# A change to a kernel

A Trainium2 kernel in raw Bass. Each change is traced through the code before it is run; then its result is given, and at the end why.

## The inputs

From the reference program:

~~~python
D_MODEL = 1024
BATCH = 1
SEQ = 256
DEPTH = 2
MIX_W = 512
N_BRANCH = 4
POOL_WINDOWS = (2, 4, 8, 16)
POOL_GROUPS = 4
POOL_GW = MIX_W // POOL_GROUPS
ATT_HEADS = 8
ATT_KV_HEADS = 2
HEAD_DIM = 64
ROPE_DIM = HEAD_DIM // 4
ROPE_THETA = 500000.0
IDX_HEADS = 8
IDX_DIM = 32
IDX_ROPE_DIM = IDX_DIM // 4
TOPK_MAX = 256
Q_BLOCK = 128
CONV_KERNEL = 31
SSM_HEADS = 8
SSM_HEAD_DIM = 64
SSM_GROUPS = 2
SSM_STATE = 64
SSM_CONV = 4
SSM_XBC = MIX_W + 2 * SSM_GROUPS * SSM_STATE
SSM_CHUNK = 128
D_FF = 2816
N_EXPERTS = 8
TOP_K = 2
D_FF_EXPERT = 3584
N_DENSE = (DEPTH + 1) // 2
N_MOE = DEPTH // 2
NORM_EPS = 1e-6
SPLIT_SIZES = (MIX_W, ATT_HEADS * HEAD_DIM, 2 * ATT_KV_HEADS * HEAD_DIM, IDX_HEADS * IDX_DIM, IDX_DIM, IDX_HEADS,
               2 * MIX_W, MIX_W, SSM_XBC, SSM_HEADS, N_BRANCH * D_MODEL)
IN_W = sum(SPLIT_SIZES)
kernel_name = 'hybrid_pool_dsa_conformer_ssd_moe'
~~~

The reference program's inputs, by name, type and shape:

~~~text
x: float32 [1, 256, 1024]
norm_mix: float32 [2, 1024]
w_in: float32 [2, 1024, 7984]
pool_w: float32 [2, 4, 128, 128]
pool_scale: float32 [2, 512]
conv_dw: float32 [2, 31, 512]
conv_b: float32 [2, 512]
conv_ln_g: float32 [2, 512]
conv_ln_b: float32 [2, 512]
ssm_conv_w: float32 [2, 4, 768]
ssm_conv_b: float32 [2, 768]
ssm_dt_bias: float32 [2, 8]
ssm_a_log: float32 [2, 8]
ssm_d: float32 [2, 8]
ssm_norm: float32 [2, 512]
w_br: float32 [2, 4, 512, 1024]
w_out: float32 [2, 1024, 1024]
norm_ffn: float32 [2, 1024]
ffn_w_gate: float32 [1, 1024, 2816]
ffn_w_up: float32 [1, 1024, 2816]
ffn_w_down: float32 [1, 2816, 1024]
moe_router: float32 [1, 1024, 8]
moe_w_gate: float32 [1, 8, 1024, 3584]
moe_w_up: float32 [1, 8, 1024, 3584]
moe_w_down: float32 [1, 8, 3584, 1024]
final_norm: float32 [1024]
~~~

## The kernel

This version passes the check below. Parts that the changes do not touch are left out, as marked.

~~~python
import numpy as np
import concourse.bass as bass
from concourse import mybir
from contextlib import ExitStack
D = 1024
T = 256
NB = T // 128
KT = D // 128
MIX = 512
MG = MIX // 128
F_DENSE = 2816
F_EXP = 3584
# ... lines 13 to 40 left out
CHUNKS = [("a", 2, "A"), ("gt", 2, "A"), ("kiwi", 2, "A"), ("kvqi", 2, "A"), ("q", 2, "A"), ("pool", 2, "A"),
# ... lines 42 to 44 left out
          ("g1h0", 2, "A"), ("g1h1", 2, "A"), ("br1h0", 1, "D"), ("br1h1", 1, "D"),
# ... lines 46 to 60 left out
for _n, _w in (("ident", 128), ("tri", 128), ("ones", 128), ("strict", 128), ("rotq", 128), ("roti", 128),
# ... lines 62 to 70 left out
    PARAMS[_n] = (_c, _w)
    _c += _w
NPARAM = _c
A_P, A_YPAD, A_CACC, A_QK, A_IDX = 0, 2176, 3320, 4344, 5624
A_KI, A_V, A_UPAD, A_XBCP, A_XBC, A_Z, A_GATES = 6392, 6904, 7160, 8248, 9802, 11338, 12362
A_SCORE, A_MASK, A_MISC = 14410, 14794, 15178
A_END = 15178 + 400
A_RAW = 0
A_SG, A_HID = 3 * PANEL, 3 * PANEL + 1024
def build(nc, x_d, gains_d, consts_d, params_d, w_in, w_br, w_out, fg, fu, fd, mg, mu, md, out_d):
    f32, f32r, i32 = mybir.dt.float32, mybir.dt.float32r, mybir.dt.int32
    ALU, ACT, AX = mybir.AluOpType, mybir.ActivationFunctionType, mybir.AxisListType
    ctx = ExitStack()
    with ctx:
        def sb(name, shape, dt=f32):
            return ctx.enter_context(nc.sbuf_tensor(name, shape, dt))
        def sem(name):
            return ctx.enter_context(nc.semaphore(name))
        raw_ring = sb("raw_ring", [128, MRING * PANEL])
        hi_ring = sb("hi_ring", [128, HRING, PANEL], f32r)
        lo_ring = sb("lo_ring", [128, HRING, PANEL], f32r)
        x = sb("x", [128, NB, D])
        hT_hi = sb("hT_hi", [128, KT, T], f32r)
        hT_lo = sb("hT_lo", [128, KT, T], f32r)
        act_hi = sb("act_hi", [128, 2048], f32r)
        act_lo = sb("act_lo", [128, 2048], f32r)
        hid_hi = sb("hid_hi", [128, 2, STEP_F], f32r)
        hid_lo = sb("hid_lo", [128, 2, STEP_F], f32r)
        pick = sb("pick", [128, NB, 128], f32r)
        pickT = sb("pickT", [128, NB, 128], f32r)
        ident_r = sb("ident_r", [128, 128], f32r)
        rt_hi = sb("rt_hi", [128, 64], f32r)
        rt_lo = sb("rt_lo", [128, 64], f32r)
        consts = sb("consts", [128, NCONST])
        params = sb("params", [128, NPARAM])
        gain = sb("gain", [128, D])
        mrg = sb("mrg", [128, 2 * D])
        arena = sb("arena", [128, A_END])
        small = sb("small", [128, 64])
        meta = sb("meta", [1, 4], i32)
        pairs = [ctx.enter_context(nc.psum_tensor(f"pair{i}", [128, 1024], f32)) for i in range(2)]
        aux = ctx.enter_context(nc.psum_tensor("aux", [128, 2048], f32))
        def C(n):
            return consts[:, CONSTS[n][0]:CONSTS[n][0] + CONSTS[n][1]]
        def W(n, i=0, k=1):
            o = PARAMS[n][0]
            return params[:, o + i:o + i + k]
        def ar(o, n):
            return arena[:, o:o + n]
        def ar3(o, a, b):
            return arena[:, o:o + a * b].rearrange("p (a b) -> p a b", b=b)
        def raw(slot):
# ... lines 123 to 128 stand in the diff
        x_in, ident_in, const_in, param_in, gain_in, stored = sem("x_in"), sem("ident_in"), sem("const_in"), sem("param_in"), sem("gain_in"), sem("stored")
        hi_ready, lo_ready, panel_used = sem("hi_ready"), sem("lo_ready"), sem("panel_used")
        emptied = {"A": sem("emptied_by_act"), "D": sem("emptied_by_dve")}
        v_done, a_done = sem("v_done"), sem("a_done")
        names = ["squared", "meaned", "rooted", "normed", "turned", "hT_hi_done", "hT_lo_done",
                 "ki_turned", "ki_copied", "rotated", "roped", "k_swapped", "k_copied", "indexed", "relued", "scored",
                 "masked", "glued", "conved", "ln_summed", "centred", "ln_squared", "ln_varied", "ln_rooted",
                 "ln_scaled", "ln_sig", "pooled", "pool_mixed", "branch_f", "branch_hi", "branch_lo", "merged_done",
                 "merged_hi", "merged_lo", "logits_done", "logits_read", "negmax_done", "exped", "probs_done",
                 "probs_turned", "probs_copied", "attended", "att_copied", "xbc_sig", "xbc_done",
                 "dt_abs", "dt_exp", "dt_plus", "dt_ln", "dt_done", "a_exp", "xs_turned", "xd_done", "cb_done", "cbm_done",
                 "acol_done", "acol_read", "arow_done", "arow_read", "decay_exp", "mixm_done", "y_done", "y_read", "z_sig",
                 "gated", "rms_squared", "rms_summed", "rms_rooted", "merge_read", "out_read",
                 "gu_silu", "hid_done", "hid_hi_done", "hid_lo_done", "hid_turned", "down_done", "down_read",
                 "router_split", "routed_T", "routed_copied", "routed", "route_read", "route_exp", "masks_done", "counted", "tables_done", "pick_done",
                 "pick_turned", "pickT_done", "gathered", "hx_hi_done", "hx_lo_done", "oe_hi_done", "oe_lo_done",
                 "scattered", "x_added", "meta_done", "hN_hi_done", "hN_lo_done", "final_done", "ident_done", "pads_done",
                 "extra_done", "router_hi", "xbc_tap", "one_set", "z_done", "dense_added"]
        S = {n: sem(n) for n in names}
        block = ctx.enter_context(nc.Block())
        MIX_BASE = [0, MIX_PANELS + DENSE_PANELS]
        DENSE_BASE = MIX_PANELS
        EXP_BASE = MIX_BASE[1] + MIX_PANELS
        uses = [0] * FRING
        MSLOT = [[], []]
        DENSE_USE0, EXP_USE0 = None, None
        for L in range(2):
            for i in range(MIX_PANELS):
                s = i % MRING
                MSLOT[L].append((s, uses[s]))
                uses[s] += 1
            if L == 0:
                DENSE_USE0 = list(uses)
                for i in range(DENSE_PANELS):
                    uses[i % FRING] += 1
            else:
                EXP_USE0 = list(uses)
        MREADY = [{}, {}]
        last_user = {}
        def ev(L, name):
            who = CHUNKS[CH_INDEX[name]][2]
            n = sum(1 for c in CHUNKS[:CH_INDEX[name] + 1] if c[2] == who)
            return emptied[who], L * (N_EVA if who == "A" else N_EVD) + n
        def pair_of(name):
            return pairs[CH_INDEX[name] % 2]
        def used_after(L, name):
            return MIX_BASE[L] + CH_PANEL[name] + CHUNKS[CH_INDEX[name]][1]
        def pos_a(s):
            return 3 * s - 1 if not (isinstance(s, int) and s == 0) else 0
        def pos_d(s, n):
            return 3 * n - 1 if isinstance(s, int) and s == n - 1 else 3 * s + 4
        def ffn_span(n):
# ... lines 181 to 297 left out
        def _(act):
# ... lines 299 to 303 left out
            def to_hi(p, slot, use, cols, h=None):
# ... lines 305 to 307 left out
                nc.scalar.activation(hi_ring[:, h, 0:cols], raw(slot)[:, 0:cols], ACT.Copy).then_inc(hi_ready, 1)
# ... lines 309 to 324 left out
            def norm_hi(n):
                for j in range(4):
                    act.wait_ge(S["turned"], 4 * n + j + 1)
                    nc.scalar.activation(hT_hi[:, 2 * j:2 * j + 2, :].rearrange("p k t -> p (k t)"),
                                         aux[:, j * 512:(j + 1) * 512], ACT.Copy).then_inc(S["hT_hi_done"], 1)
            def mixer(L):
# ... lines 331 to 341 left out
                def evac(out, in_, func=ACT.Copy, scale=1.0, last=False):
# ... lines 343 to 352 left out
                if L == 0:
                    act.wait_ge(ident_in, 16)
                    nc.scalar.activation(ident_r[:, :], C("ident"), ACT.Copy).then_inc(S["ident_done"], 1)
                after("a")
                evac(ar(A_P, 1024), pair_of("a")[:, :], last=True)
                after("gt")
                evac(ar(A_P + 1024, 1024), pair_of("gt")[:, :], ACT.Sigmoid, last=True)
                after("kiwi")
                g = pair_of("kiwi")
                for b in range(NB):
                    evac(ar3(A_KI + b * 128, 4, 32), g[:, b * 40:b * 40 + 32].unsqueeze(1).broadcast_to([128, 4, 32]))
# ... lines 364 to 372 left out
                evac(ar3(A_UPAD, 4, PPAD + T)[:, :, PPAD:], pair_of("pool")[:, :].rearrange("p (g t) -> p g t", t=T), last=True)
                act.wait_ge(S["ki_turned"], L + 1)
                nc.scalar.activation(ar(A_IDX + 512, 256), aux[:, 0:256], ACT.Copy).then_inc(S["ki_copied"], 1)
                after("xbc0")
                evac(ar3(A_XBCP, 6, SPAD + T)[:, 0:4, SPAD:], pair_of("xbc0")[:, :].rearrange("p (g t) -> p g t", t=T), last=True)
                after("xbc1")
                g = pair_of("xbc1")
                evac(ar3(A_XBCP, 6, SPAD + T)[:, 4:6, SPAD:], g[:, 0:512].rearrange("p (g t) -> p g t", t=T))
# ... lines 381 to 385 left out
                    h = int(name[3])
                    evac(ar(A_GATES + h * 1024, 1024), pair_of(name)[:, :], ACT.Sigmoid, last=True)
                def branch_hi(i, src=A_UPAD):
                    nc.scalar.activation(act_hi[:, (i % 2) * 1024:(i % 2 + 1) * 1024], ar(src, 1024), ACT.Copy)\
                       .then_inc(S["branch_hi"], 1)
                def relu(b):
                    act.wait_ge(S["indexed"], 2 * L + b + 1)
                    if b == 0:
                        act.wait_ge(S["pooled"], L + 1)
                    else:
                        act.wait_ge(S["scored"], 2 * L + b)
                    w = 128 * (b + 1)
                    nc.scalar.activation(ar3(A_P, 8, w).rearrange("p (h j) w -> p j h w", j=4),
                                         aux[:, :].rearrange("p (j c) -> p j c", j=4)[:, :, 0:2 * w]
                                         .rearrange("p j (h w) -> p j h w", w=w), ACT.Relu).then_inc(S["relued"], 1)
                act.wait_ge(S["centred"], L + 1)
                nc.scalar.activation(ar(A_YPAD, 1024), ar(A_CACC, 1024), ACT.Square).then_inc(S["ln_squared"], 1)
                act.wait_ge(S["dt_abs"], L + 1)
                nc.scalar.activation(ar(A_MISC + 48, 16), ar(A_MISC + 48, 16), ACT.Exp, scale=-1.0).then_inc(S["dt_exp"], 1)
                nc.scalar.activation(ar(A_MISC + 112, 8), W("a_log", 0, 8), ACT.Exp).then_inc(S["a_exp"], 1)
                act.wait_ge(S["dt_plus"], L + 1)
                nc.scalar.activation(ar(A_MISC + 80, 16), ar(A_MISC + 64, 16), ACT.Ln).then_inc(S["dt_ln"], 1)
                after("z")
                evac(ar(A_Z, 1024), pair_of("z")[:, :], last=True)
                act.wait_ge(*ev(L, "lnvar"))
                nc.scalar.activation(ar(A_MISC + 128, T), ar(A_MISC + 128, T), ACT.Sqrt).then_inc(S["ln_rooted"], 1)
                hi_upto(CH_PANEL["g2h1"] + 1)
                act.wait_ge(S["ln_scaled"], L + 1)
                for g in range(MG):
                    ins = nc.scalar.activation(ar(A_YPAD + g * T, T), ar(A_CACC + g * T, T), ACT.Sigmoid,
                                               scale=W("ln_g", g), bias=W("ln_b", g))
                ins.then_inc(S["ln_sig"], 1)
                gate("g2h0")
                hi_upto(CH_PANEL["br2h1"])
                act.wait_ge(S["branch_f"], 2 * L + 1)
                branch_hi(0, A_CACC)
                act.wait_ge(S["k_swapped"], L + 1)
                nc.scalar.activation(ar(A_KI, 256), aux[:, 0:256], ACT.Copy).then_inc(S["k_copied"], 1)
                gate("g2h1")
                relu(0)
                act.wait_ge(S["pool_mixed"], L + 1)
                for g in range(MG):
                    ins = nc.scalar.activation(ar(A_UPAD + g * T, T), pair_of("pooly")[:, g * T:(g + 1) * T], ACT.Copy,
                                               scale=W("pool_scale", g))
                ins.then_inc(emptied["A"], 1)
                act.wait_ge(*ev(L, "pooly"))
                branch_hi(1)
                hi_upto(25)
                relu(1)
                hi_upto(26)
                def exps(u):
                    j, b = u % 4, u // 4
# ... lines 438 to 454 stand in the diff
                for u in range(8):
                    hi_upto(UNIT_PANEL + u + 2)
# ... lines 457 to 464 stand in the diff
                        gate("g0h1", "br2h1")
                    if u == 6:
                        gate("g1h0", "br0h0")
# ... lines 468 to 473 stand in the diff
                gate("g1h1", "br0h1")
                def decay(h):
                    act.wait_ge(S["arow_read"], 8 * L + h + 1)
                    e = A_YPAD + (h % 2) * 384
                    nc.scalar.activation(ar(e, 384), ar(e, 384), ACT.Exp).then_inc(S["decay_exp"], 1)
                for h in range(8):
                    if h % 2 == 0:
                        hi_upto(HEAD_PANEL + h // 2 + 3)
                    decay(h)
                gate("g3h0", "br1h0")
                hi_upto(CH_PANEL["br3h0"] + 1)
                act.wait_ge(S["gated"], L + 1)
                nc.scalar.activation(ar(A_P, 1024), ar(A_XBCP, 1024), ACT.Square).then_inc(S["rms_squared"], 1)
                act.wait_ge(*ev(L, "rmsum"))
                nc.scalar.activation(ar(A_MISC + 128, T), ar(A_MISC + 128, T), ACT.Sqrt).then_inc(S["rms_rooted"], 1)
                act.wait_ge(S["branch_f"], 2 * L + 2)
                branch_hi(3)
                gate("g3h1", "br1h1")
                hi_upto(CH_PANEL["out0"] + 1)
                for h in range(2):
                    hi_upto(CH_PANEL["out0"] + 2 + h)
                    act.wait_ge(*ev(L, f"br3h{h}"))
                    act.wait_ge(panel_used, used_after(L, f"br{BR_ORDER[2 + h]}h1"))
                    nc.scalar.activation(act_hi[:, h * 1024:(h + 1) * 1024], mrg[:, h * 1024:(h + 1) * 1024], ACT.Copy)\
                       .then_inc(S["merged_hi"], 1)
                hi_upto(MIX_PANELS)
            def ffn_stream(base, use0, n, silu, hid_hi_op, ahead=False, start=lambda: None, middle=lambda: None, last=lambda: None):
                def hi(c, i):
                    slot = c % FRING
                    to_hi(base + c + 6 * i, slot, use0(slot) + c // FRING + i, PANEL, (BASE_MOD[0] + c) % HRING)
                def step(s0, i):
                    silu(s0, i)
                    if s0 < n - 1:
                        hi(3 * s0 + 3, i)
                        if s0 == 1:
                            middle()
                        hid_hi_op(s0, i)
                        hi(3 * s0 + 4, i)
                        if s0 < n - 2:
                            hi(3 * s0 + 5, i)
                    else:
                        hi(3 * n - 1, i)
                        hid_hi_op(s0, i)
                        last()
                if not ahead:
                    hi(0, 0)
                    hi(1, 0)
                start()
                hi(2, 0)
                step(0, 0)
                step(1, 0)
                reps = ffn_span(n)
# ... lines 526 to 544 left out
            def dense_hid_hi(s0, i):
# ... lines 546 to 549 left out
                nc.scalar.activation(act_hi[:, o:o + 512], ar(A_HID + o, 512), ACT.Copy).then_inc(S["hid_hi_done"], 1)
# ... lines 551 to 554 left out
            nc.scalar.activation(rt_hi[:, :], W("router", 0, 64), ACT.Copy).then_inc(S["router_hi"], 1)
# ... lines 556 to 559 left out
            nc.scalar.activation(act_hi[:, :], mrg[:, :], ACT.Copy).then_inc(S["hN_hi_done"], 1)
            act.wait_ge(S["routed_T"], 1)
            nc.scalar.activation(arena[0:8, A_MISC:A_MISC + 256], aux[0:8, 1024:1280], ACT.Copy).then_inc(S["routed_copied"], 1)
            act.wait_ge(S["route_read"], 1)
            nc.scalar.activation(small[:, 12:14], small[:, 10:12], ACT.Exp).then_inc(S["route_exp"], 1)
            def hx_hi(j):
                act.wait_ge(S["gathered"], j + 1)
                nc.scalar.activation(hT_hi[:, 0:4, :].rearrange("p k t -> p (k t)"), aux[:, 1024:2048], ACT.Copy)\
                   .then_inc(S["hx_hi_done"], 1)
            def expert(j, first=False):
# ... lines 570 to 577 left out
                def hid_hi_op(s0, i):
# ... lines 579 to 581 left out
                    nc.scalar.activation(hid_hi[:, s0 % 2, :], pairs[s0 % 2][:, 512:512 + STEP_F], ACT.Copy)\
                       .then_inc(S["hid_hi_done"], 1)
                def pickT_copy():
                    act.wait_ge(S["pick_turned"], j + 1)
                    nc.scalar.activation(pickT[:, :, :].rearrange("p b t -> p (b t)"), aux[:, 1024:1280], ACT.Copy)\
# ... lines 587 to 589 left out
            def output_hi(j):
                act.wait_ge(panel_used, EXP_BASE + (j + 1) * EXP_PANELS)
                nc.scalar.activation(hT_hi[:, 4:8, :].rearrange("p k t -> p (k t)"), aux[:, 0:1024], ACT.Copy)\
# ... lines 593 to 611 left out
        def _(pe):
# ... lines 613 to 621 left out
            def norm(n):
                if n == 0:
                    pe.wait_ge(ident_in, 16)
                for b in range(NB):
                    pe.wait_ge(S["normed"], 2 * n + b + 1)
                    for k in range(KT):
                        ins = pe.transpose(aux[:, k * T + b * 128:k * T + (b + 1) * 128], hN[:, b, k * 128:(k + 1) * 128],
                                           C("ident"))
                        if b == NB - 1 and k % 2:
                            ins.then_inc(S["turned"], 1)
            def mixer(L):
# ... lines 633 to 653 left out
                def t_panel(name, kh, groups=4, width=512):
                    g = pair_of(name)
                    if kh == 0:
                        free(name)
                    if name == "a":
                        pe.wait_ge(S["hT_lo_done"], 8 * L + 2 * kh + 2)
                    def body(w):
                        for i in range(groups):
                            ins = t_block(g[:, i * T:(i + 1) * T], w, i * 128, kh, kh == 0 and i % 2 == 0)
                        if name == "xbc1":
                            for b in range(NB):
                                ins = n_block(g[:, 512 + b * 8:520 + b * 8], w, 256, 8, b, kh, kh == 0 and b == 0)
                        return ins
                    panel(width, body)
                def t_chunk(name, groups=4, width=512):
                    for kh in range(2):
                        t_panel(name, kh, groups, width)
# ... lines 671 to 693 left out
                for b in range(NB):
                    ins = pe.transpose(aux[:, b * 128:(b + 1) * 128], ar(A_KI + b * 128, 128), C("ident"))
# ... lines 696 to 701 left out
                for i in range(8):
                    src = ar(A_IDX + i * T, T) if i < 3 else ar(A_QK + (i - 3) * T, T)
                    ins = pe.matmul(aux[:, i * T:(i + 1) * T], C("roti") if i < 3 else C("rotq"), src, start=True, stop=True)
                ins.then_inc(S["rotated"], 1)
                t_chunk("xbc1", 2, 264)
                t_panel("z", 0)
                free("lnsum")
                pe.wait_ge(S["conved"], 4 * CONV_W * (L + 1))
                for g in range(MG):
                    ins = pe.matmul(pair_of("lnsum")[:, 0:T], C("ones"), ar(A_CACC + g * T, T), start=(g == 0), stop=(g == 3))
                ins.then_inc(S["ln_summed"], 1)
                t_panel("z", 1)
                free("lnvar")
                pe.wait_ge(S["ln_squared"], L + 1)
                for g in range(MG):
                    ins = pe.matmul(pair_of("lnvar")[:, 0:T], C("ones"), ar(A_YPAD + g * T, T), start=(g == 0), stop=(g == 3))
                ins.then_inc(S["ln_varied"], 1)
                t_chunk("g2h0")
                t_chunk("g2h1")
                pe.wait_ge(S["roped"], L + 1)
                pe.matmul(aux[:, 0:256], C("swap"), ar(A_QK + 1024, 256), start=True, stop=True).then_inc(S["k_swapped"], 1)
                def index(b):
                    w = 128 * (b + 1)
                    if b == 0:
                        pe.wait_ge(S["k_copied"], L + 1)
                    else:
                        pe.wait_ge(S["relued"], 2 * L + 1)
                    for h in range(8):
                        r = 32 * (h % 4)
                        ins = pe.matmul(aux[:, 512 * (h % 4) + (h // 4) * w:512 * (h % 4) + (h // 4 + 1) * w],
                                        arena[r:r + 32, A_IDX + (h // 4) * T + b * 128:A_IDX + (h // 4) * T + (b + 1) * 128],
                                        arena[r:r + 32, A_IDX + 512:A_IDX + 512 + w], start=True, stop=True)
                    ins.then_inc(S["indexed"], 1)
                index(0)
                free("pooly")
                pe.wait_ge(S["pooled"], L + 1)
                for g in range(MG):
                    o = A_UPAD + g * (PPAD + T) + PPAD
                    ins = pe.matmul(pair_of("pooly")[:, g * T:(g + 1) * T], W("pool_w", g * 128, 128), ar(o, T),
                                    start=True, stop=True)
                ins.then_inc(S["pool_mixed"], 1)
                def branch_panel(i, h):
                    name = f"br{BR_ORDER[i]}h{h}"
                    pe.wait_ge(S["branch_lo"], 4 * L + i + 1)
                    free(name)
                    def body(w):
                        for g in range(4):
                            for k in range(4):
                                o = (i % 2) * 1024 + k * T
                                ins = split_mm(pair_of(name)[:, g * T:(g + 1) * T],
                                               (w[0][:, k, g * 128:(g + 1) * 128], w[1][:, k, g * 128:(g + 1) * 128]),
                                               (act_hi[:, o:o + T], act_lo[:, o:o + T]), k == 0 and g % 2 == 0, k == 3)
                        return ins
                    panel(512, body)
                branch_panel(0, 0)
                index(1)
                branch_panel(0, 1)
                t_panel("g0h0", 0)
                def logits(u):
                    j, b = u % 4, u // 4
                    w = 128 * (b + 1)
                    pe.wait_ge(S["relued"], 2 * L + 2)
                    if u:
                        pe.wait_ge(S["logits_read"], 8 * L + u)
                    for r in range(2):
                        kv = j // 2
                        ko = A_QK + 1024 if kv == r else A_KI
                        ins = pe.matmul(aux[:, r * 512:r * 512 + w],
# ... lines 770 to 792 stand in the diff
                          lambda: branch_panel(1, 0), lambda: branch_panel(1, 1),
                          lambda: t_panel("g1h0", 0), lambda: t_panel("g1h0", 1), lambda: t_panel("g1h1", 0)]
# ... lines 795 to 807 stand in the diff
                    bT, cT = A_XBC + 4 * T, A_XBC + 5 * T
                    pe.matmul(aux[:, o:o + 256], arena[r:r + 64, bT:bT + 128], arena[r:r + 64, cT:cT + 256], start=True, stop=True)
# ... lines 810 to 816 stand in the diff
                pe.matmul(aux[:, 0:8], C("tri"), da[:, 0, :], start=True, stop=True)
                pe.matmul(aux[:, 8:16], C("ones"), da[:, 0, :], start=True, stop=False)
                pe.matmul(aux[:, 8:16], C("tri"), da[:, 1, :], start=False, stop=True).then_inc(S["acol_done"], 1)
                def arows(g):
                    if g == 0:
                        pe.wait_ge(S["acol_read"], L + 1)
                    else:
                        pe.wait_ge(S["arow_read"], 8 * L + 4)
                    for i in range(4):
                        h = 4 * g + i
                        o = i * 256
                        pe.matmul(aux[:, o:o + 256], da[:, 0, h:h + 1].broadcast_to([128, 128]),
                                  consts[:, CONSTS["tri"][0]:CONSTS["tri"][0] + 256], start=True, stop=False)
                        ins = pe.matmul(aux[:, o + 128:o + 256], da[:, 1, h:h + 1].broadcast_to([128, 128]), C("tri"),
                                        start=False, stop=True)
                    ins.then_inc(S["arow_done"], 1)
                def yhead(h):
                    pe.wait_ge(S["mixm_done"], 8 * L + h + 1)
                    if h == 0:
                        pe.wait_ge(S["cbm_done"], L + 1)
                    r, o = 64 * (h % 2), 1024 + (h // 2) * 256
                    m = A_P + 1024 + (h % 2) * 384
                    pe.matmul(aux[r:r + 64, o:o + 256], ar(A_P + h * 64, 64), ar(m, 256), start=True, stop=False)
                    ins = pe.matmul(aux[r:r + 64, o + 128:o + 256], ar(A_P + 512 + h * 64, 64), ar(m + 256, 128),
                                    start=False, stop=True)
                    ins.then_inc(S["y_done"], 1)
                arows(0)
                beside = [lambda: branch_panel(2, 0), lambda: branch_panel(2, 1), lambda: t_panel("g3h0", 0),
                          lambda: t_panel("g3h0", 1)]
                for k in range(4):
                    beside[k]()
                    if k == 1:
                        arows(1)
                    yhead(2 * k)
                    yhead(2 * k + 1)
                t_panel("g3h1", 0)
                free("rmsum")
                pe.wait_ge(S["rms_squared"], L + 1)
                for g in range(MG):
                    ins = pe.matmul(pair_of("rmsum")[:, 0:T], C("ones"), ar(A_P + g * T, T), start=(g == 0), stop=(g == 3))
                ins.then_inc(S["rms_summed"], 1)
                t_panel("g3h1", 1)
                branch_panel(3, 0)
                branch_panel(3, 1)
                for h in range(2):
                    name = f"out{h}"
                    free(name)
                    for kh in range(2):
                        pe.wait_ge(S["merged_lo"], 2 * L + kh + 1)
                        def body(w):
                            for b in range(NB):
                                for k in range(4):
# ... lines 869 to 940 left out
            for b in range(NB):
                ins = pe.transpose(aux[:, b * 8:b * 8 + 8], arena[0:8, A_MISC + b * 128:A_MISC + (b + 1) * 128],
                                   consts[0:8, CONSTS["ident"][0]:CONSTS["ident"][0] + 8])
# ... lines 944 to 946 left out
            pe.matmul(aux[:, 512:520], C("strict"), m0, start=True, stop=True)
            pe.matmul(aux[:, 520:528], C("ones"), m0, start=True, stop=False)
            pe.matmul(aux[:, 520:528], C("strict"), m1, start=False, stop=True)
            pe.matmul(aux[:, 528:536], C("ones"), m0, start=True, stop=False)
            pe.matmul(aux[:, 528:536], C("ones"), m1, start=False, stop=True).then_inc(S["counted"], 1)
# ... lines 952 to 959 left out
            def expert(j, first=False):
# ... lines 961 to 973 left out
                def turn(s0, i):
                    pe.wait_ge(S["hid_done"], d0 + s0 + 2 * i + 1)
                    for k in range(2):
                        ins = pe.transpose(pairs[s0 % 2][:, 512 + k * 128:640 + k * 128],
                                           ar(A_HID + (s0 % 2) * 512 + k * 128, 128), C("ident"))
# ... lines 979 to 1034 left out
        def _(dve):
# ... lines 1036 to 1061 left out
            def mixer(L, add_dense=None):
# ... lines 1063 to 1075 left out
                upad = ar3(A_UPAD, 4, PPAD + T)
                ypad = ar3(A_YPAD, 4, CPAD + T)
                xpad = ar3(A_XBCP, 6, SPAD + T)
# ... lines 1079 to 1087 left out
                link(nc.vector.tensor_tensor(ypad[:, :, CPAD:], ar3(A_P, 4, T), ar3(A_P + 1024, 4, T), ALU.mult))
                c0 = 4 * CONV_W * L
                for t in range(CONV_W):
                    for g in range(MG):
                        i = t * MG + g
                        src = ypad[:, g, t:t + T]
                        dst = ar(A_CACC + g * T, T)
# ... lines 1095 to 1106 left out
                cacc = ar3(A_CACC, 4, T)
# ... lines 1108 to 1111 left out
                link(nc.vector.tensor_tensor(ar3(A_MISC + 16, 2, 8), ar3(A_MISC + 16, 2, 8),
# ... lines 1113 to 1117 left out
                for o, n, rot, cs, sn in ((A_IDX, 3, 0, "cosi", "sini"), (A_QK, 5, 3 * T, "cosq", "sinq")):
                    v = ar3(o, n, T)
                    r = ar3(A_P, n, T)
                    link(nc.vector.tensor_tensor(r, aux[:, rot:rot + n * T].rearrange("p (n t) -> p n t", t=T),
                                                 C(sn).unsqueeze(1).broadcast_to([128, n, T]), ALU.mult))
                    link(nc.vector.tensor_tensor(v, v, C(cs).unsqueeze(1).broadcast_to([128, n, T]), ALU.mult))
# ... lines 1124 to 1141 left out
                s1, s2 = ar3(A_P, 4, PPAD + T), ar3(A_P + 4 * (PPAD + T), 4, PPAD + T)
                link(nc.vector.memset(ar(A_P, 8 * (PPAD + T)).rearrange("p (g t) -> p g t", t=PPAD + T)[:, :, 0:PPAD], 0.0))
# ... lines 1144 to 1164 left out
                for g in range(MG):
                    ins = nc.vector.tensor_scalar(ar(A_CACC + g * T, T), ar(A_CACC + g * T, T), W("ln_g", g), W("ln_b", g),
                                                  ALU.mult, ALU.add)
                link(ins)
                nc.vector.tensor_tensor(ar(A_CACC, 1024), ar(A_CACC, 1024), ar(A_YPAD, 1024), ALU.mult).then_inc(S["branch_f"], 1)
# ... lines 1170 to 1187 left out
                def score(b):
# ... lines 1189 to 1192 left out
                    for h in range(8):
                        ins = nc.vector.scalar_tensor_tensor(sc, ar(A_P + h * w, w), ar(A_MISC + 8 * b + h, 1),
# ... lines 1195 to 1202 left out
                    best = small[:, 16:24]
                    for _ in range(rounds):
                        link(nc.vector.max(best, sc))
                        link(nc.vector.match_replace(sc, best, sc, TAKEN))
                def topk_mask(b):
                    w = 128 * (b + 1)
                    mask = ar(A_MASK + 128 * b, w)
                    link(nc.vector.tensor_scalar(mask, ar(A_SCORE + 128 * b, w), TAKEN, None, ALU.is_equal))
                    link(nc.vector.tensor_tensor(mask[:, w - 128:w], mask[:, w - 128:w], C("causal"), ALU.mult))
                    link(nc.vector.tensor_scalar(mask, mask, 1.0, -FAR, ALU.subtract, ALU.mult))
                branch_lo(0, A_CACC)
                lo_upto(24)
                branch_lo(1)
                score(0)
                take(0, 2)
                merge(0, 0)
                lo_upto(25)
                take(0, TOPK // 8 - 2)
                topk_mask(0)
                merge(0, 1)
                lo_upto(26)
                def dt_finish():
                    dve.wait_ge(S["dt_plus"], L + 1)
                    link(nc.vector.tensor_scalar(mi(384), mi(64), 1.0, None, ALU.subtract))
                    dve.wait_ge(S["dt_ln"], L + 1)
                    link(nc.vector.tensor_scalar(mi(64), mi(384), 0.0, None, ALU.is_equal))
                    nc.vector.tensor_tensor(mi(80), mi(80), mi(64), ALU.add)
                    link(nc.vector.tensor_tensor(mi(384), mi(384), mi(64), ALU.add))
                    link(nc.vector.reciprocal(mi(384), mi(384)))
                    link(nc.vector.tensor_tensor(mi(80), mi(80), mi(384), ALU.mult))
                    link(nc.vector.tensor_tensor(mi(80), mi(80), mi(48), ALU.mult))
                    link(nc.vector.scalar_tensor_tensor(mi(16), mi(16), 0.0, mi(80), ALU.max, ALU.add))
                    dve.wait_ge(S["a_exp"], L + 1)
                    nc.vector.scalar_tensor_tensor(ar3(A_MISC + 32, 2, 8), ar3(A_MISC + 16, 2, 8), -1.0,
                                                   mi(112, 8).unsqueeze(1).broadcast_to([128, 2, 8]), ALU.mult, ALU.mult)\
                      .then_inc(S["dt_done"], 1)
                taps = [(t, g) for t in range(SSM_W) for g in range(6)]
                def ssm_taps(k):
                    for _ in range(k):
                        t, g = taps.pop(0)
                        src, dst = xpad[:, g, t:t + T], ar(A_XBC + g * T, T)
                        i = t * 6 + g
                        if t == 0:
                            ins = nc.vector.tensor_scalar(dst, src, W("ssm_w", g * SSM_W), W("ssm_b", g), ALU.mult, ALU.add)
                        else:
                            dve.wait_ge(S["xbc_tap"], 24 * L + i - 5)
                            ins = nc.vector.scalar_tensor_tensor(dst, src, W("ssm_w", g * SSM_W + t), dst, ALU.mult, ALU.add)
                        ins.then_inc(S["xbc_tap"], 1)
                for u in range(8):
                    j, b = u % 4, u // 4
                    w = 128 * (b + 1)
# ... lines 1254 to 1260 stand in the diff
                    dve.wait_ge(S["logits_read"], 8 * L + u + 1)
                    nc.vector.tensor_reduce(mi(96, 2), lg, AX.X, ALU.max, negate=True).then_inc(S["negmax_done"], 1)
                    if u < 6:
                        ssm_taps(4)
                    dve.wait_ge(S["exped"], 8 * L + u + 1)
                    link(nc.vector.reciprocal(mi(100, 2), mi(98, 2)))
                    nc.vector.tensor_tensor(pr, pr, mi(100, 2).unsqueeze(2).broadcast_to([128, 2, w]), ALU.mult)\
                      .then_inc(S["probs_done"], 1)
                    if u == 0:
                        score(1)
                    elif u < 4:
                        take(1, (3, 3, 2)[u - 1])
                        if u == 3:
                            topk_mask(1)
                    elif u < 6:
                        merge(1, u - 4)
                        if u == 5:
                            dt_finish()
                    elif u == 6:
                        dve.wait_ge(S["xbc_sig"], L + 1)
                        nc.vector.tensor_tensor(ar(A_XBC, 1536), ar(A_XBC, 1536), ar(A_P, 1536), ALU.mult).then_inc(S["xbc_done"], 1)
                lo_upto(HEAD_PANEL + 1)
                dve.wait_ge(S["xs_turned"], L + 1)
                for b in range(NB):
                    dst = ar3(A_P + b * 512, 8, 64)
                    ins = nc.vector.tensor_tensor(dst, aux[:, b * 512:(b + 1) * 512].rearrange("p (h d) -> p h d", d=64),
                                                  mi(16 + 8 * b, 8).unsqueeze(2).broadcast_to([128, 8, 64]), ALU.mult)
                ins.then_inc(S["xd_done"], 1)
                branch_lo(2)
                dve.wait_ge(S["cb_done"], L + 1)
                for g in range(2):
                    o, c = A_CACC + 384 * g, 1024 + 512 * g
                    nc.vector.tensor_tensor(ar(o, 128), aux[:, c:c + 128], C("tri"), ALU.mult)
                    nc.vector.tensor_copy(ar(o + 128, 128), aux[:, c + 128:c + 256])
                    ins = nc.vector.tensor_tensor(ar(o + 256, 128), aux[:, c + 256:c + 384], C("tri"), ALU.mult)
                ins.then_inc(S["cbm_done"], 1)
                dve.wait_ge(S["acol_done"], L + 1)
                nc.vector.tensor_copy(mi(64), aux[:, 0:16]).then_inc(S["acol_read"], 1)
                dve.wait_ge(S["acol_read"], L + 1)
                dve.wait_ge(S["cbm_done"], L + 1)
                def seg(h):
                    dve.wait_ge(S["arow_done"], 2 * L + h // 4 + 1)
                    if h >= 2:
                        dve.wait_ge(S["mixm_done"], 8 * L + h - 1)
                    e, o = A_YPAD + (h % 2) * 384, (h % 4) * 256
                    nc.vector.tensor_scalar(ar(e, 256), aux[:, o:o + 256], mi(64 + h, 1), 0.0, ALU.subtract, ALU.min)
                    nc.vector.tensor_scalar(ar(e + 256, 128), aux[:, o + 128:o + 256], mi(72 + h, 1), 0.0, ALU.subtract,
                                            ALU.min).then_inc(S["arow_read"], 1)
                def mixm(h):
                    dve.wait_ge(S["decay_exp"], 8 * L + h + 1)
                    if h >= 2:
                        dve.wait_ge(S["y_done"], 8 * L + h - 1)
                    e, q = A_YPAD + (h % 2) * 384, A_P + 1024 + (h % 2) * 384
                    nc.vector.tensor_tensor(ar(q, 384), ar(e, 384), ar(A_CACC + 384 * (h // 4), 384), ALU.mult)\
# ... lines 1315 to 1329 left out
                y = ar3(A_XBCP, 4, T)
# ... lines 1331 to 1434 left out
            mask, lgt, oh0, key, oh1, l2 = (ar3(R + 16 * k, 2, 8) for k in range(6))
            comb_t = ar3(R + 96, 2, SLOTS)
            pos_t = ar3(R + 96 + 2 * SLOTS, 2, SLOTS)
            p1 = ar3(R + 96 + 4 * SLOTS, 2, 8)
# ... lines 1439 to 1441 left out
            tmp = ar3(R + 224, 2, 8)
            rev = C("rev8").unsqueeze(1).broadcast_to([128, 2, 8])
            def make_pick(j):
                for b in range(NB):
                    ins = nc.vector.tensor_scalar(pick[:, b, :], C("iota"), arena[:, bass.ds(R + 96 + 2 * SLOTS + b * SLOTS + j, 1)],
# ... lines 1447 to 1481 left out
            for r in range(EXTRA):
# ... lines 1483 to 1491 left out
                link(nc.vector.tensor_tensor(tmp[:, 0, :], sel, C("iota8"), ALU.mult))
# ... lines 1493 to 1549 left out
def constants():
# ... lines 1551 to 1554 left out
    put("ident", np.eye(128))
# ... lines 1556 to 1589 left out
    for L in range(2):
# ... lines 1591 to 1609 left out
~~~

## The check

Each version is built for the chip and then run in the instruction-level simulator with its race detector on. The run must end, and the outputs must be finite and agree with the reference within bounds. A version can fail by a data race, a semaphore race, a deadlock, NaN or inf, wrong values, a read of memory that it has not written, or a refusal by the build. The simulator fills memory that was never written with NaN and refuses most reads of bytes that still belong to an earlier tile.

## Change 1, to the kernel above

~~~diff
--- before.py
+++ after.py
@@ -123,6 +123,8 @@
             if slot < MRING:
                 return raw_ring[:, slot * PANEL:(slot + 1) * PANEL]
             return arena[:, A_RAW + (slot - MRING) * PANEL:A_RAW + (slot - MRING + 1) * PANEL]
+        PROBS = (A_CACC + 512, A_P + 1536)
+        PROBS_T = (A_YPAD, A_YPAD + 512)
         hN = mrg[:, :].rearrange("p (b d) -> p b d", b=NB)
         merged = mrg[:, :].rearrange("p (g t) -> p g t", t=T)
         raw_in = [sem(f"raw_in{i}") for i in range(FRING)]
@@ -438,17 +440,19 @@
                     w = 128 * (b + 1)
                     act.wait_ge(S["negmax_done"], 8 * L + u + 1)
                     for r in range(2):
-                        ins = nc.scalar.activation(ar(A_CACC + 512 + r * 256, w), ar(A_CACC + r * 256, w), ACT.Exp,
+                        ins = nc.scalar.activation(ar(PROBS[u % 2] + r * 256, w), ar(A_CACC + r * 256, w), ACT.Exp,
                                                    bias=ar(A_MISC + 96 + r, 1), accum_out=ar(A_MISC + 98 + r, 1))
                     ins.then_inc(S["exped"], 1)
                 def probs_out(u):
                     j, b = u % 4, u // 4
                     act.wait_ge(S["probs_turned"], 8 * L + u + 1)
+                    if u > 1:
+                        act.wait_ge(S["attended"], 8 * L + u - 1)
                     n = 2 * (b + 1) * 128
-                    nc.scalar.activation(ar(A_YPAD, n), aux[:, 1024:1024 + n], ACT.Copy).then_inc(S["probs_copied"], 1)
+                    nc.scalar.activation(ar(PROBS_T[u % 2], n), aux[:, 1024:1024 + n], ACT.Copy).then_inc(S["probs_copied"], 1)
                 def att_out(u):
                     j, b = u % 4, u // 4
-                    act.wait_ge(S["attended"], 8 * L + u + 1)
+                    act.wait_ge(S["attended"], 8 * L + max(u + 1, 8 if u == 6 else 0))
                     nc.scalar.activation(ar(A_UPAD + j * T + b * 128, 128), aux[:, 1536 + j * 128:1664 + j * 128], ACT.Copy)\
                        .then_inc(S["att_copied"], 1)
                 act.wait_ge(S["branch_lo"], 4 * L + 2)
@@ -457,8 +461,9 @@
                     exps(u)
                     hi_upto(UNIT_PANEL + u + 3)
                     if u:
-                        att_out(u - 1)
-                    probs_out(u)
+                        probs_out(u - 1)
+                    if u > 1:
+                        att_out(u - 2)
                     if u == 0:
                         gate("g0h0", "br2h0")
                     if u == 2:
@@ -468,6 +473,8 @@
                         act.wait_ge(S["xbc_tap"], 24 * (L + 1))
                         nc.scalar.activation(ar(A_P, 1536), ar(A_XBC, 1536), ACT.Sigmoid).then_inc(S["xbc_sig"], 1)
                         nc.scalar.activation(ar(A_XBCP, 1024), ar(A_Z, 1024), ACT.Sigmoid).then_inc(S["z_sig"], 1)
+                probs_out(7)
+                att_out(6)
                 att_out(7)
                 act.wait_ge(S["att_copied"], 8 * (L + 1))
                 branch_hi(2)
@@ -770,23 +777,28 @@
                                         arena[64 * r:64 * r + 64, A_QK + j * T + b * 128:A_QK + j * T + (b + 1) * 128],
                                         arena[64 * r:64 * r + 64, ko:ko + w], start=True, stop=True)
                     ins.then_inc(S["logits_done"], 1)
+                def turn_probs(u):
+                    j, b = u % 4, u // 4
+                    nb = b + 1
+                    pe.wait_ge(S["probs_done"], 8 * L + u + 1)
+                    if u:
+                        pe.wait_ge(S["probs_copied"], 8 * L + u)
+                    for r in range(2):
+                        for s in range(nb):
+                            o = 1024 + (r * nb + s) * 128
+                            ins = pe.transpose(aux[:, o:o + 128], ar(PROBS[u % 2] + r * 256 + s * 128, 128), C("ident"))
+                    ins.then_inc(S["probs_turned"], 1)
                 def attend(u):
                     j, b = u % 4, u // 4
                     nb = b + 1
-                    pe.wait_ge(S["probs_done"], 8 * L + u + 1)
-                    for r in range(2):
-                        for s in range(nb):
-                            o = 1024 + (r * nb + s) * 128
-                            ins = pe.transpose(aux[:, o:o + 128], ar(A_CACC + 512 + r * 256 + s * 128, 128), C("ident"))
-                    ins.then_inc(S["probs_turned"], 1)
                     pe.wait_ge(S["probs_copied"], 8 * L + u + 1)
-                    if b:
-                        pe.wait_ge(S["att_copied"], 8 * L + j + 1)
+                    if u:
+                        pe.wait_ge(S["att_copied"], 8 * L + min(u, 6))
                     o = 1536 + j * 128
                     for r in range(2):
                         for s in range(nb):
                             v = ar(A_V + s * 128 + (j // 2) * 64, 64)
-                            ins = pe.matmul(aux[64 * r:64 * r + 64, o:o + 128], v, ar(A_YPAD + (r * nb + s) * 128, 128),
+                            ins = pe.matmul(aux[64 * r:64 * r + 64, o:o + 128], v, ar(PROBS_T[u % 2] + (r * nb + s) * 128, 128),
                                             start=(s == 0), stop=(s == nb - 1))
                     ins.then_inc(S["attended"], 1)
                 beside = [lambda: t_panel("g0h0", 1), lambda: t_panel("g0h1", 0), lambda: t_panel("g0h1", 1),
@@ -795,13 +807,21 @@
                 for u in range(8):
                     logits(u)
                     beside[u]()
-                    attend(u)
+                    if u:
+                        turn_probs(u - 1)
+                    if u > 1:
+                        attend(u - 2)
                 pe.wait_ge(S["xbc_done"], L + 1)
+                pe.wait_ge(S["logits_read"], 8 * (L + 1))
                 for b in range(NB):
                     for g in range(MG):
                         ins = pe.transpose(aux[:, b * 512 + g * 128:b * 512 + (g + 1) * 128],
                                            ar(A_XBC + g * T + b * 128, 128), C("ident"))
                 ins.then_inc(S["xs_turned"], 1)
+                t_panel("g1h1", 1)
+                turn_probs(7)
+                attend(6)
+                attend(7)
                 pe.wait_ge(S["att_copied"], 8 * (L + 1))
                 for g in range(2):
                     r, o = 64 * g, 1024 + 512 * g
@@ -810,7 +830,6 @@
                     ins = pe.matmul(aux[:, o + 256:o + 384], arena[r:r + 64, bT + 128:bT + 256],
                                     arena[r:r + 64, cT + 128:cT + 256], start=True, stop=True)
                 ins.then_inc(S["cb_done"], 1)
-                t_panel("g1h1", 1)
                 da = ar3(A_MISC + 32, 2, 8)
                 pe.wait_ge(S["dt_done"], L + 1)
                 pe.wait_ge(S["xd_done"], L + 1)
@@ -1254,7 +1273,7 @@
                     lo_upto(UNIT_PANEL + u + 2)
                     dve.wait_ge(S["logits_done"], 8 * L + u + 1)
                     lg = ar3(A_CACC, 2, 256)[:, :, 0:w]
-                    pr = ar3(A_CACC + 512, 2, 256)[:, :, 0:w]
+                    pr = ar3(PROBS[u % 2], 2, 256)[:, :, 0:w]
                     nc.vector.scalar_tensor_tensor(lg, aux[:, 0:1024].rearrange("p (r c) -> p r c", r=2)[:, :, 0:w], 0.125,
                                                    ar(A_MASK + 128 * b, w).unsqueeze(1).broadcast_to([128, 2, w]),
                                                    ALU.mult, ALU.add).then_inc(S["logits_read"], 1)
~~~

### Trace

1. The hunks, in order.
- `PROBS = (A_CACC + 512, A_P + 1536)` gives arena 3832..4344 and 1536..2048. `PROBS_T` gives 2176..2688 and 2688..3200.
- `exps` writes `PROBS[u % 2]`. `probs_out` gains a wait on `attended` and writes `PROBS_T[u % 2]`. `att_out(6)` waits for `attended` 8.
- The ACT loop runs `probs_out(u-1)` and `att_out(u-2)`.
- The ACT tail gains `probs_out(7)` and `att_out(6)`.
- On PE, `turn_probs` is split from `attend` and waits on `probs_copied`. `attend` waits `att_copied >= min(u, 6)`.
- The PE loop lags by one and two units. A `logits_read >= 8` wait precedes the xs transposes. The tail is `t_panel("g1h1", 1)`, `turn_probs(7)`, `attend(6)`, `attend(7)`.
- The old `t_panel("g1h1", 1)` is removed.
- On DVE, `pr` becomes `PROBS[u % 2]`.

`aux` is 2048 fp32 columns, four banks: X0 = 0..511, X1 = 512..1023, X2 = 1024..1535, X3 = 1536..2047. Counts below are for L = 0.

2. Can the loop deadlock? At trip u, PE needs `logits_read >= u`, `probs_done >= u` and `probs_copied >= u-1` for `turn_probs(u-1)`. For `attend(u-2)` it needs `probs_copied >= u-1` and `att_copied >= u-2`. ACT issues `probs_out(u-2)` and `att_out(u-3)` in its trip u-1.
- u=2: `attend(0)` needs `probs_copied >= 1`, from ACT trip 1, which needs `turn_probs(0)` from PE trip 1.
- u=4: `attend(2)` needs `att_copied >= 2`, from `att_out(1)` in ACT trip 3, which needs `attend(1)` from PE trip 3.
- u=7: `attend(5)` needs `att_out(4)` from ACT trip 6, which needs `attend(4)` from PE trip 6.

Each of these PE waits points to an earlier trip. The bodies of `panel`, `hi_upto` and `gate` are left out.

3. Does the tail close a cycle? `probs_out(7)` needs `probs_turned >= 8` and `attended >= 6`. PE runs `turn_probs(7)` after `probs_copied >= 7`, set in ACT trip 7. `attend(6)` needs `att_copied >= 6`, from `att_out(5)` in ACT trip 7. `attend(7)` needs `probs_copied >= 8` and `att_copied >= 6`. `att_out(6)` waits for 8, which follows. `xbc_done` comes from DVE u=6 after `xbc_sig`, set in ACT trip 6. The moved `t_panel("g1h1", 1)` keeps its place in the panel sequence: after `t_panel("g1h1", 0)` and before `branch_panel(2, 0)`. DVE issues `lo_upto(UNIT_PANEL + 9)` at u=7 and `lo_upto(HEAD_PANEL + 1)` before it waits on `xs_turned`. The printed waits form no cycle.

4. Bank X2: the transposes of `turn_probs(u)` wait `probs_copied >= u`, so the read of unit u-1 has finished. `probs_out(u)` waits `probs_turned >= u+1`. The cb matmuls into 1024 and 1536 wait `att_copied >= 8`, and `attend(7)` earlier waited `probs_copied >= 8`. X2 is ordered both ways.

5. Bank X3: `attend(u)` for u ≤ 6 waits until all earlier `att_out` reads are done. `att_out(u)` waits `attended >= u+1`, and `attend(u+1)` waits `att_copied >= u+1`. `attend(7)` writes 1920..2047 with only 6 copies done, but `att_out(6)` is held until `attended >= 8`. Does `start=True` of unit 7 harm unit 6 at 1792..1919? The Trainium skill, PSUM — Partial Sum Buffer, states that the first matmul of a group clears the bits of the bank and leaves the data. The group of unit 6 is complete, so its values remain for the copy.

6. `PROBS_T`: `probs_out(u)` overwrites the slot that `attend(u-2)` read, and waits `attended >= u-1`, which is exactly that unit. The largest write is n = 512, ending at 3200, below A_CACC = 3320. `seg` later writes A_YPAD after `arow_done`, which follows `att_copied >= 8` on PE. Nothing is left open here.

7. Banks X0 and X1: the xs transposes now come without `attend(7)` before them. The new wait `logits_read >= 8` orders them after the last DVE read of the logits.

8. Does `exps(u)` overwrite `PROBS[u % 2]` while `turn_probs(u-2)` reads it? ACT ran `probs_out(u-2)` in trip u-1, behind `probs_turned >= u-1`. For u=7 that is `probs_out(5)` with `probs_turned >= 6`. The in-place DVE multiply on `pr` for u-2 signalled `probs_done`, which that same transpose waited for. The wait covers it.

9. Who else uses `PROBS[1]` = 1536..2048 during the loop? `relu(1)` writes `ar3(A_P, 8, 256)` = 0..2048, and `score(1)` reads `ar(A_P + h * w, w)`, with h = 6 and 7 at 1536..2048. `score(1)` runs on DVE at u == 0. `exps(1)` waits `negmax_done >= 2`, incremented by the `tensor_reduce` of DVE trip 1, which is issued after `score(1)` and after the wait `logits_read >= 2`. The end of `score` is left out, but the increment of that later `tensor_reduce` covers its reads. On ACT, `relu(1)` completed before `logits(0)`, through `relued >= 2`. The sigmoid at u == 6 writes `ar(A_P, 1536)` = 0..1536 and stops just short of the buffer.

10. The use of A_P after the loop. DVE writes `dst = ar3(A_P + b * 512, 8, 64)` = 0..1024 after `xs_turned`; that misses 1536. `mixm(h)` writes `A_P + 1024 + (h % 2) * 384`, that is 1024..1408 and 1408..1792, which overlaps `PROBS[1]`, last read by `turn_probs(7)`. `mixm` waits `decay_exp`, which follows `arow_read`, `arow_done`, and on PE the wait `att_copied >= 8`. That chain passes through `probs_turned` = 8, so the overlap is ordered.

11. `PROBS[0]` after the loop: the cbm writes cover A_CACC + 0..768 and overlap 512..768. They wait `cb_done`, which follows `att_copied >= 8`. The last reader is `turn_probs(6)`, well before.

12. Were waits lost that guarded `lg` and the MISC scalars? The DVE write of `lg` for u+1 follows `exped >= u+1` in DVE trip u. The same wait guards `mi(96, 2)`. `exps(u+1)` writes `mi(98, 2)` after `negmax_done >= u+2`, behind the linked reciprocal. None of these relied on the old `attend`. The xd multiply reads X0 and X1 while PE writes X2 and X3, which are different banks. `att_out` writes A_UPAD behind `branch_lo >= 2`, as printed before the loop.

13. Semaphore totals remain 8 per layer for `probs_turned`, `probs_copied`, `attended` and `att_copied`. Each has one incrementing engine, so every wait value names one instruction. Does `logits(u+1)` now overlap unguarded work? It waits `logits_read >= u+1` and writes X0 and X1 only. Operands are fp32 arena slices and PSUM outputs of the earlier shapes, and no memory is added. Every byte of `PROBS[1]` that a transpose reads, `r * 256 + s * 128` up to w, is written by `exps` of the same unit.

14. No certain fault follows from the printed lines. The tail access most exposed is the `attend(7)` write into X3 beside the uncopied unit 6, closed by `max(u + 1, 8 if u == 6 else 0)`. The riskiest new access overall is `exps(1)` writing 1536..2048 after the reads of `score(1)`; the printed order is `act.wait_ge(S["negmax_done"], 8 * L + u + 1)`. A data race is possible, and a stall in the unseen panel ring is less so. The forecast is that the version passes.

Verdict before the run: it passes the check (chance of passing: 77 in 100).

### Result

The version passed the check. It also gave the right result on a Trainium2 chip.

## Why change 1 passed

A near version failed with a data race:

~~~text
PsumBankConflict: PSUM bank conflict (core 0): PE WRITE(aux) and the earlier Activation READ(aux) both use PSUM bank 7, partitions 0-31, and nothing orders them: the earlier instruction is Activation instruction #85 and engine PE is only synchronized with Activation instructions through #84.
Prior Instruction I-1177 : ACT Activation wait:S[attended]>=1 out=[dt.float32@arena_set+7160:[[15578, 128], [1, 128]]] in=[dt.float32@aux_set+1536:[[2048, 128], [1, 128]], 0, 1, 0] func=ActivationFunctionType.Copy  update:S[att_copied]++1
[cut]
~~~

From that version to this one:

~~~diff
--- before.py
+++ after.py
@@ -453,5 +453,5 @@
                 def att_out(u):
                     j, b = u % 4, u // 4
-                    act.wait_ge(S["attended"], 8 * L + u + 1)
+                    act.wait_ge(S["attended"], 8 * L + max(u + 1, 8 if u == 6 else 0))
                     nc.scalar.activation(ar(A_UPAD + j * T + b * 128, 128), aux[:, 1536 + j * 128:1664 + j * 128], ACT.Copy)\
                        .then_inc(S["att_copied"], 1)
@@ -793,6 +793,6 @@
                     nb = b + 1
                     pe.wait_ge(S["probs_copied"], 8 * L + u + 1)
-                    if b:
-                        pe.wait_ge(S["att_copied"], 8 * L + j + 1)
+                    if u:
+                        pe.wait_ge(S["att_copied"], 8 * L + min(u, 6))
                     o = 1536 + j * 128
                     for r in range(2):
~~~

`aux[:, 1536:2048]` is one PSUM bank of 512 fp32 columns. All `attend` outputs (`o = 1536 + j * 128`) and all `att_out` reads fall in it. The Trainium skill, PSUM — Partial Sum Buffer, gives the rule: two engines on one bank and quadrant at once collide, even at different columns.

The near version waited only `if b:`, so units 1 to 3 had no wait on `att_copied`. The message names I-1177, waiting `attended >= 1` and reading `aux_set+1536`: this is `att_out(0)`. The writer is not printed, but the waits fix it as `attend(1)`, at 1664..1791: `attend(2)` and later units wait `probs_copied >= 3`, which ACT sets after `att_out(0)`. `attend(1)` waits `probs_copied >= 2`, set by `probs_out(1)`, which ACT issues just before `att_out(0)`; that fits #84 and #85.

In the kernel before the change, `att_out(u - 1)` came before `probs_out(u)`. The change swaps that order, so the wait on `probs_copied` no longer lies behind that copy.

Here `pe.wait_ge(S["att_copied"], 8 * L + min(u, 6))` holds `attend(u)` until u copies are done, for u from 1 to 6. `attend(7)` goes ahead with 6 done, and `max(u + 1, 8 if u == 6 else 0)` holds `att_out(6)` until that write completes. Dropping only this second wait: not run.

The trace in hindsight. Step 5 decided it: it treated 1536..2047 as one bank and checked both `min(u, 6)` and the wait for `attended >= 8`. Step 14 named the tail wait but not the `min(u, 6)` wait, whose absence produced the near version's message.

Steps 2 and 3 rested on the left-out `panel`, `hi_upto` and `gate`; the run ended, so no stall arose. Step 9 ordered `exps(1)` after the reads of `score(1)` at arena 1536..2048 through `negmax_done >= 2`; the race detector reported nothing there. The chip run gave the right result, which does not show which line orders that pair.

To carry over. When a software pipeline is deepened and a PSUM copy-out moves later in its engine's queue, check every TensorE write against every read of the same bank, whatever the columns. Recheck each wait that was covered only through a later instruction's increment, and run the tail trips separately.
